# A change to a kernel

A Trainium2 kernel in raw Bass. Each change is traced through the code before it is run; then its result is given, and at the end why.

## The inputs

From the reference program:

~~~python
D_MODEL = 1024
BATCH = 1
SEQ = 1024
DEPTH = 1
CHUNK = 64
EPS = 1e-6
A_HEADS = 8
A_HEAD_DIM = 64
A_WIDTH = A_HEADS * A_HEAD_DIM
A_PAST_CHUNKS = 8
A_BAND = A_PAST_CHUNKS + 1
A_MAX_REL = 128
B_HEADS = 4
B_HEAD_DIM = 128
B_WIDTH = B_HEADS * B_HEAD_DIM
CONV_K = 4
FFN_HIDDEN = ((8 * D_MODEL + 3 * 256 - 1) // (3 * 256)) * 256
N_MOD = 6
IN_SIZES = (A_WIDTH, A_WIDTH, A_WIDTH, 3 * B_WIDTH, B_WIDTH, B_HEADS, B_HEADS, D_MODEL, D_MODEL)
IN_DIM = sum(IN_SIZES)
IN_SPLITS = tuple(int(s) for s in np.cumsum(IN_SIZES)[:-1])
kernel_name = "hybrid_chunk_attn_gated_deltanet_adaln"
_drawn_inputs = setup_inputs
def setup_inputs(seed: int = 0) -> dict:
    key = jax.random.key(seed)
    ks = jax.random.split(key, 18)
    f32 = jnp.float32
    def nrm(k, shape, scale):
        return jax.random.normal(k, shape, f32) * scale
    x = nrm(ks[0], (BATCH, SEQ, D_MODEL), 1.0)
    c = nrm(ks[1], (BATCH, D_MODEL), 1.0)
    w_ada = nrm(ks[2], (DEPTH, D_MODEL, N_MOD * D_MODEL), 0.5 * D_MODEL ** -0.5)
    b_ada = nrm(ks[3], (DEPTH, N_MOD * D_MODEL), 0.02)
    norm1_g = 1.0 + nrm(ks[4], (DEPTH, D_MODEL), 0.02)
    norm2_g = 1.0 + nrm(ks[5], (DEPTH, D_MODEL), 0.02)
    w_in = nrm(ks[6], (DEPTH, D_MODEL, IN_DIM), D_MODEL ** -0.5)
    rel_table = nrm(ks[7], (DEPTH, A_HEADS, 2 * A_MAX_REL + 1), 0.2)
    w_conv = nrm(ks[8], (DEPTH, CONV_K, 3 * B_WIDTH), CONV_K ** -0.5)
    a_log = jnp.log(jax.random.uniform(ks[9], (DEPTH, B_HEADS), f32, 1.0, 16.0))
    dt = jnp.exp(jax.random.uniform(ks[10], (DEPTH, B_HEADS), f32, math.log(1e-3), math.log(1e-1)))
    dt_bias = dt + jnp.log(-jnp.expm1(-dt))
    gdn_norm_g = 1.0 + nrm(ks[11], (DEPTH, B_HEAD_DIM), 0.02)
    w_branch_a = nrm(ks[12], (DEPTH, A_WIDTH, D_MODEL), A_WIDTH ** -0.5)
    w_branch_b = nrm(ks[13], (DEPTH, B_WIDTH, D_MODEL), B_WIDTH ** -0.5)
    w_out = nrm(ks[14], (DEPTH, D_MODEL, D_MODEL), D_MODEL ** -0.5)
    w_ffn_in = nrm(ks[15], (DEPTH, D_MODEL, 2 * FFN_HIDDEN), D_MODEL ** -0.5)
    w_ffn_out = nrm(ks[16], (DEPTH, FFN_HIDDEN, D_MODEL), FFN_HIDDEN ** -0.5)
    final_g = 1.0 + nrm(ks[17], (D_MODEL,), 0.02)
    return {"x": x, "c": c, "w_ada": w_ada, "b_ada": b_ada, "norm1_g": norm1_g,
            "norm2_g": norm2_g, "w_in": w_in, "rel_table": rel_table, "w_conv": w_conv,
            "a_log": a_log, "dt_bias": dt_bias, "gdn_norm_g": gdn_norm_g,
            "w_branch_a": w_branch_a, "w_branch_b": w_branch_b, "w_out": w_out,
            "w_ffn_in": w_ffn_in, "w_ffn_out": w_ffn_out, "final_g": final_g}
def setup_inputs(seed=0):
    import zlib
    import numpy as np
    out = dict(_drawn_inputs(seed))
    spreads = {}
    factors = {'b_ada': 3.085,
     'norm1_g': 8.0,
     'norm2_g': 8.0,
     'rel_table': 8.0,
     'a_log': 3.767,
     'gdn_norm_g': 8.0,
     'final_g': 2.881}
    for name, (base, spread) in spreads.items():
        noise = np.random.default_rng([zlib.crc32(name.encode()), seed]).standard_normal(out[name].shape)
        drawn = base * np.exp(spread * noise) if base else spread * noise
        out[name] = jnp.asarray(drawn.astype(out[name].dtype))
    for name, factor in factors.items():
        out[name] = (out[name] * factor).astype(out[name].dtype)
    return out
~~~

## The kernel

This version passes the check below. Parts that the changes do not touch are left out, as marked.

~~~python
from contextlib import ExitStack
import concourse.bass as bass
from concourse import mybir
F32 = mybir.dt.float32
F32R = mybir.dt.float32r
I32 = mybir.dt.int32
ALU = mybir.AluOpType
ACT = mybir.ActivationFunctionType
AX_X = mybir.AxisListType.X
P = 128
S = 1024
D = 1024
KT = D // P
NT = S // P
HALF = S // 2
# ... lines 16 to 19 left out
B_H, B_D = 4, 128
# ... lines 21 to 26 left out
BLK = 32
NBLK = B_H * (P // BLK)
# ... lines 29 to 38 left out
ADA_PER = 8
# ... lines 40 to 42 left out
    def __init__(self, eng, sem, base=0):
        self.eng, self.sem, self.base, self.n = eng, sem, base, 0
    def link(self, ins):
        ins.then_inc(self.sem, 1)
        self.n += 1
        self.eng.wait_ge(self.sem, self.base + self.n)
def bc(ap, n):
    return ap.unsqueeze(2).broadcast_to([ap.shape[0], ap.shape[1], n])
def bc_mid(ap, n):
    return ap.unsqueeze(1).broadcast_to([ap.shape[0], n, ap.shape[1]])
def heads(ap):
    return ap.rearrange("p (h c) -> p h c", h=B_H)
# ... lines 55 to 62 left out
def hybrid_layer(nc, x, c, w_ada, b_ada, norm1_g, norm2_g, w_in, rel_rev, w_conv, a_log, dt_bias,
                 gdn_norm_g, w_branch_a, w_branch_b, w_out, w_ffn_in, w_ffn_out, final_g, out):
    with ExitStack() as ctx:
        def sbin(stack, name, shape, dt=F32):
            return stack.enter_context(nc.sbuf_tensor(name, shape, dt))
# ... lines 68 to 71 left out
        def sem(name):
            return ctx.enter_context(nc.semaphore(name))
# ... lines 74 to 84 left out
        pk_d = dram("pk_d", [NT, P, 3, B_H * P])
        low_d = dram("low_d", [NT, NBLK, BLK, BLK])
# ... lines 87 to 96 left out
        incl = sb("incl", [P, P])
        after = sb("after", [P, P])
# ... lines 99 to 124 left out
        with ExitStack() as st0:
            adab = sbin(st0, "adab", [P, 2, KT, 512])
            asum = sbin(st0, "asum", [P, 2, 512])
            xr = sbin(st0, "xr", [P, 4, D])
# ... lines 129 to 133 left out
        with ExitStack() as st1:
            def b1(n):
# ... lines 136 to 147 stand in the diff
            tkq = sbin(st1, "tkq", [P, 2, NT, B_H])
            cj = sbin(st1, "cj", [P, NT, B_H])
            cr = sbin(st1, "cr", [P, NT, B_H])
# ... lines 151 to 157 left out
            with ExitStack() as stp:
                LB = sbin(stp, "LB", [P, BLK, BLK])
                Xi = sbin(stp, "Xi", [P, BLK, BLK])
                pr = sbin(stp, "pr", [P, BLK * BLK // 4])
                gk = sbin(stp, "gk", [P, 4, B_H, P])
                gm = sbin(stp, "gm", [P, 2, B_H * P])
# ... lines 164 to 172 left out
            om, on, ybst = b1("om"), b1("on"), b1("ybst")
            yast = sbin(st1, "yast", [P, S])
            a_raw = sbin(st1, "a_raw", [P, 2, KT, P])
# ... lines 176 to 187 left out
        with ExitStack() as st4:
            sbin(st4, "xT_kept", [P, KT, S])
            frow = sbin(st4, "frow", [P, NT, D])
            gbc = sbin(st4, "gbc", [P, D])
        with ExitStack() as pst:
            ps = [psin(pst, f"ps{n}", [P, S]) for n in range(2)]
            aS = psin(pst, "aS", [P, S])
            aT = psin(pst, "aT", [P, HALF])
            gps = psin(pst, "gps", [P, HALF])
# ... lines 197 to 216 left out
        ab_read, abT_mm, ab_abs, ab_exp, g_ready, gc_mm, eg_ready = (sem(n) for n in (
            "ab_read", "abT_mm", "ab_abs", "ab_exp", "g_ready", "gc_mm", "eg_ready"))
        gk_in = [sem(f"gk_in{n}") for n in range(4)]
        pre_mm = [sem("pre_mm0"), sem("pre_mm1")]
        pre_read = [sem("pre_read0"), sem("pre_read1")]
        pk_stored = [sem("pk_stored0"), sem("pk_stored1")]
        gv_in, xm_ready = sem("gv_in"), sem("xm_ready")
        gst_in, gdn_mm, gdn_read = sem("gst_in"), sem("gdn_mm"), sem("gdn_read")
        gm_ready, ssk_ready, cj_ready, cr_ready, nk_ready = (sem(n) for n in (
            "gm_ready", "ssk_ready", "cj_ready", "cr_ready", "nk_ready"))
        ec_ready, ct_ready, kd_ready, neg_ready, S_zero = (sem(n) for n in (
# ... lines 228 to 231 left out
        a_in = [sem("a_in0"), sem("a_in1")]
        asc_ready, adam_mm, ada_all = sem("asc_ready"), sem("adam_mm"), sem("ada_all")
# ... lines 234 to 253 left out
        D_CONV, D_A, D_B, D_M, D_O, D_F = 5, 13, 29, 45, 53, 61
        def raw_count(ds, i=0):
            return 16 * (ds // NR + 1) + 16 * i
        w_ada_v = w_ada.rearrange("(k p) c -> p k c", p=P)
        w_in_v = w_in.rearrange("(k p) c -> p k c", p=P)
        w_a_v = w_branch_a.rearrange("(k p) c -> p k c", p=P)
        w_b_v = w_branch_b.rearrange("(k p) c -> p k c", p=P)
        w_o_v = w_out.rearrange("(k p) c -> p k c", p=P)
# ... lines 262 to 269 stand in the diff
        TQ_AT = {(d, k): 4 * (d - 11) + k // 2 for d in (11, 12) for k in (0, 2, 4, 6)}
        def group(d):
# ... lines 272 to 278 left out
        def fifth(s):
            return ps[(D_B + s // 8 + 1) % 2][:, 0:P]
        def hd(t, h):
            return t[:, h * P:(h + 1) * P]
        def ext_skew(h):
            v = ext_d[bass.ds(h, 1), P - 1:P - 1 + P * (EXT - 1)]
            return v.rearrange("a (p n) -> (a p) n", n=EXT - 1)[:, 0:2 * P]
        def diagonal(t, d):
            return heads(t[d * BLK:(d + 1) * BLK, :])[:, :, d * BLK:(d + 1) * BLK]
        def diagonal_d(dram_t, t, d):
            return dram_t[bass.ds(t, 1)].rearrange("a (h d) i j -> (a d) i h j", h=B_H)[d]
# ... lines 290 to 293 left out
        def _(sp):
            def load_unit(ds, i, view, col):
                if ds >= NR:
                    sp.wait_ge(wlo_ready, ds - NR + 1 + 4 * i)
                sp.dma_start(w_raw[:, ds % NR], view[:, :, bass.ds(col, P)]).then_inc(raw_in[ds % NR], 16)
# ... lines 299 to 308 left out
            def load_ada(n):
                if n >= 2:
                    sp.wait_ge(mod_mm, n - 1)
                for e, col in enumerate((SH1 * P, SC1 * P)):
                    sp.dma_start(adab[:, n % 2, :, e * 256:(e + 1) * 256],
                                 w_ada_v[:, :, col + n * 256:col + (n + 1) * 256]).then_inc(ada_in[n % 2], 16)
# ... lines 315 to 319 left out
            for d in range(2):
                load_unit(d, 0, w_in_v, C_AB if d == 0 else C_QKVB + group(1) * P)
            sp.dma_start(rrow[:, :], rel_rev).then_inc(rel_in, 16)
            sp.dma_start(negA[:, :], bass.AP(a_log.tensor, 0, [[0, P], [1, B_H]])).then_inc(misc_in, 16)
            sp.dma_start(dtb[:, :], bass.AP(dt_bias.tensor, 0, [[0, P], [1, B_H]])).then_inc(misc_in, 16)
            for n in range(1, 4):
                load_ada(n)
            def load_pre(t, first):
                e = t % 2
                if first == 0:
                    sp.wait_ge(pre_mm[e], 12 + (t - 4) // 2 + 1 if t >= 4 else 12)
                elif t >= 4:
                    sp.wait_ge(pre_mm[e], 3 * ((t - 4) // 2 + 1))
                sp.dma_start(gk[:, t % 4], qkvb_d.rearrange("(g q) t -> q g t", q=P)[:, first:first + 4, t * P:(t + 1) * P])\
                    .then_inc(gk_in[t % 4], 16)
# ... lines 335 to 338 left out
            def store_pre(t):
                e = t % 2
# ... lines 341 to 349 stand in the diff
                    sp.wait_ge(xt_read, NT)
                    sp.dma_start(xT_d.rearrange("(k p) t -> p k t", p=P), xT0[:, :, :]).then_inc(xT_stored, 16)
# ... lines 352 to 354 left out
                if d == 8:
# ... lines 356 to 359 left out
                    for t in range(4):
                        load_pre(t, 4)
                if d >= 9:
                    pair = (2 * (d - 9), 2 * (d - 9) + 1)
                    if d <= 10:
                        for t in pair:
                            load_pre(t + 4, 4)
                    for t in pair:
                        store_pre(t)
            for e in range(2):
                sp.wait_ge(pk_stored[e], 80 * (NT // 2))
            sp.dma_start(LB[:, :, :].rearrange("p i j -> p (i j)"), low_d.rearrange("t b i j -> (t b) (i j)"))\
                .then_inc(low_in, 16)
            sp.wait_ge(est_stored[0], 16 * 4)
            sp.wait_ge(est_stored[1], 16 * 4)
# ... lines 375 to 383 stand in the diff
                    .then_inc(landed, 16)
            def after_step(t, q):
                value = sp.to_reg(t * NQ + q + 1 + LEAD)
# ... lines 387 to 392 left out
            def load_el(t):
                sp.dma_start(el[:, :, :], pk_d[bass.ds(t, 1)].rearrange("a p n c -> (a p) n c")[:, 1:3])\
# ... lines 395 to 401 left out
            def load_kd(t):
                sp.dma_start(kdr[:, :], pk_d[bass.ds(t, 1)].rearrange("a p n c -> (a p) n c")[:, 0])\
# ... lines 404 to 407 left out
            def load_inverse(t):
                for d in range(P // BLK):
                    sp.dma_start(diagonal(Um, d), diagonal_d(inv_d, t, d)).then_inc(inv_in, 16)
            def next_inverse(t):
                after_step(t, Q_U6)
# ... lines 413 to 429 stand in the diff
                    store_conv(12)
                    sp.wait_ge(conv_stored[0], 32)
                    sp.wait_ge(conv_stored[1], 32)
                    load_gst(0, slice(8, 12), gv_in)
                load_ada_columns(i, 2)
# ... lines 435 to 441 left out
                load_ada_columns(i, 3)
                next_gst(i)
                load_unit(D_A + 3, i, w_in_v, i * P + A_COLS[3])
                load_ada_columns(i, 4)
                next_el(i)
                load_ada_columns(i, 5)
                next_inverse(i)
                if last:
                    load_unit(D_B, 0, w_in_v, C_GA)
                else:
                    load_unit(D_A + 4, i, w_in_v, i * P + (P + C_QA))
                for a in (6, 7):
                    load_ada_columns(i, a)
                if last:
# ... lines 456 to 465 stand in the diff
            projection_a(3, last=True)
            def load_heads(i, e):
                sp.wait_ge(ast_free[e], i + LEAD)
                for n, base in enumerate((C_QA, C_KA, C_VA)):
# ... lines 470 to 484 stand in the diff
                    next_el(i + 4)
                    next_inverse(i + 4)
                    load_unit(D_B + 4, i, w_in_v, i * (2 * P) + (2 * P + C_GA))
                    load_unit(D_B + 5, i, w_in_v, i * (2 * P) + (3 * P + C_GA))
# ... lines 489 to 492 left out
            def load_merge_unit(ds, i):
                sp.wait_ge(wlo_ready, ds - NR + 1 + 4 * i)
                cols = bass.ds(i * (4 * P) + (ds - D_M) * P, P)
# ... lines 496 to 519 left out
            def load_gates(b):
# ... lines 521 to 523 left out
                for n, t in enumerate((ga_d, gb_d)):
                    sp.dma_start(gst2[:, n, :], t[bass.ds(b * P, P), :]).then_inc(gate_in, 16)
# ... lines 526 to 558 left out
            sp.dma_start(gbc[:, :], bass.AP(final_g.tensor, 0, [[0, P], [1, D]])).then_inc(gbc_in, 16)
# ... lines 560 to 564 left out
        def _(pool):
# ... lines 566 to 570 left out
            pool.memset(incl[:, :], 1.0).then_inc(pool_chain, 1)
# ... lines 572 to 578 left out
            pool.affine_select(out=incl[:, :], in_=incl[:, :], compare_op=ALU.is_ge, fill=0.0,
# ... lines 580 to 587 left out
            for n, b in enumerate((BLK, 2 * BLK)):
# ... lines 589 to 610 left out
            def masked_gates(t):
                e = t % 2
                if t >= 2:
                    pool.wait_ge(pre_mm[e], 3 * (t // 2) - 2)
                pool.tensor_tensor(heads(gm[:, e]), bc_mid(incl[:, :], B_H), bc(g[:, t, :], P), ALU.mult)\
                    .then_inc(gm_ready, 1)
# ... lines 617 to 631 stand in the diff
            pool.wait_ge(lo_ready, KT)
            pool.wait_ge(xT_stored, 16)
            pool.wait_ge(g_ready, 1)
            masked_gates(0)
            masked_gates(1)
            pool.memset(St[:, :], 0.0).then_inc(S_zero, 1)
            pool.memset(on[:, :], 0.0).then_inc(on_ready, 1)
            pool.memset(Um[:, :], 0.0).then_inc(xi_zero, 1)
            pool.memset(Xi[:, :, :], 0.0).then_inc(xi_zero, 1)
            pool.wait_ge(xi_zero, 2)
            pool.affine_select(out=Xi[:, :, :], in_=Xi[:, :, :], compare_op=ALU.not_equal, fill=1.0,
# ... lines 643 to 656 stand in the diff
                    part = pr[:, 0:m * n].rearrange("p (c r) -> p c r", c=m)
                    ch.link(pool.tensor_tensor(part, bc_mid(LB[:, j, j + 1:], m), Xi[:, 0:m, j:j + 1]
# ... lines 659 to 662 left out
                    else:
                        ins.then_inc(xi_ready, 1)
# ... lines 665 to 672 stand in the diff
                                   heads(ybst[:, :])).then_inc(yb_stored, 16)
                    pool.wait_ge(el_in, t * 16 + 16)
                    for n in range(2):
                        pool.tensor_tensor(heads(Ct[:, n, :]), heads(el[:, 1]), bc_mid(lvl[:, n, :], B_H),
                                           ALU.mult).then_inc(ct_ready, 1)
                    pool.wait_ge(yb_stored, t * 16 + 16)
                    pool.sem_inc(yb_free, 1)
                if q == Q_TV:
                    pool.wait_ge(nk_ready, 1)
                    pool.wait_ge(gdn_read, t * NQ + Q_TV + 1 + LEAD)
                    ch.link(pool.tensor_tensor(heads(vn[:, :]), heads(vn[:, :]),
                                               bc(nk[:, bass.ds(t, 1), :].rearrange("p a h -> p (a h)"), P), ALU.mult))
                    pool.tensor_tensor(Xm[:, :], Xm[:, :], vn[:, :], ALU.add).then_inc(xm_ready, 1)
            pool_base = ch.n
            LINKS_POOL = 1
# ... lines 688 to 694 stand in the diff
                store(D_A + 3, i, z_d[bass.ds(i * P, P), :])
                assert ch.n == LINKS_POOL
            pool_base += 4 * LINKS_POOL
# ... lines 698 to 704 stand in the diff
                wait_apart(pv_read, i * 16 + 16 + LEAD)
                pool.dma_start(ya_d[bass.ds(i * P, P), :], yast[:, :]).then_inc(ya_stored, 16)
                store(D_B + 3, i, gb_d[bass.ds(i * (2 * P) + P, P), :])
                pool.wait_ge(ya_stored, i * 16 + 16)
                pool.sem_inc(ya_free, 1)
            pool.wait_ge(gdn_read, NT * NQ + 1 + LEAD)
            pool.dma_start(yb_d.rearrange("(h q) t -> q h t", q=P)[:, :, S:S + P], heads(ybst[:, :]))\
                .then_inc(yb_stored, 16)
        @block.tensor
        def _(pe):
            for s in (adam_mm, ast_free[0], ast_free[1], gdn_mm, o_mm):
                pe.sem_inc(s, LEAD)
            def dense_k(ds, k, dst, hi, lo, first, last):
                for n, (wt, at) in enumerate(((w_hi, hi), (w_hi, lo), (w_lo, hi))):
                    for h in range(2):
                        cols = slice(h * HALF, (h + 1) * HALF)
                        ins = pe.matmul(dst[:, cols], wt[:, ds % 2, k, :], at[:, cols],
                                        start=(first and n == 0), stop=(last and n == 2))
# ... lines 723 to 746 left out
            pe.transpose(gps[:, 0:n], vrow[:, :], ident[0:n, 0:n]).then_inc(vecT_mm, 1)
# ... lines 748 to 789 left out
            def pre_step(t, q):
                e = t % 2
                bank = (gps, aT)[e]
                pe.wait_ge(pre_read[e], 3 * (t // 2) + q)
# ... lines 794 to 804 left out
            def query_step(t):
                e = t % 2
                pe.wait_ge(pre_read[e], 12 + t // 2)
# ... lines 808 to 825 left out
            for e in range(2):
                pe.wait_ge(pre_read[e], 16)
            pe.wait_ge(S_zero, 1)
            def gdn_step(t, q, order=None):
                order = q if order is None else order
                pe.wait_ge(gdn_read, t * NQ + order + LEAD)
# ... lines 832 to 835 left out
                elif q == Q_TV:
                    pe.wait_ge(gv_in, t * 16 + 16)
                    for h in range(B_H):
                        ins = pe.transpose(hd(gps, h), gst[:, 8 + h, :], ident[:, :])
                elif q in (Q_QS, Q_KS):
                    for h in range(B_H):
                        ins = pe.matmul(hd(gps, h), gst[:, (0 if q == Q_QS else 4) + h, :], hd(St, h),
                                        start=True, stop=True)
                elif q == Q_GQ:
                    pe.wait_ge(gst_in, t * 16 + 16)
                    for h in range(B_H):
                        ins = pe.matmul(hd(gps, h), gst[:, 4 + h, :], gst[:, h, :], start=True, stop=True)
                elif q == Q_T0:
                    pe.wait_ge(inv_in, t * 64 + 64)
                    for h in range(B_H):
                        ins = pe.transpose(hd(gps, h), hd(Um, h), ident[:, :])
                elif q == Q_Y5:
                    pe.wait_ge(ct_ready, t * 2 + 1)
                    for h in range(B_H):
                        ins = pe.matmul(hd(gps, h), Ct[:, 0, h * P:(h + 1) * P], hd(Tm, h), start=True, stop=True)
                elif q == Q_U6:
                    for h in range(B_H):
                        ins = pe.matmul(hd(gps, h), hd(Tm, h), hd(Um, h), start=True, stop=True)
                elif q == Q_Z:
                    pe.wait_ge(xm_ready, t + 1)
                    for h in range(B_H):
                        ins = pe.matmul(hd(gps, h), hd(Uf, h), hd(Xm, h), start=True, stop=True)
                elif q == Q_W:
                    pe.wait_ge(ct_ready, t * 2 + 2)
                    for h in range(B_H):
                        ins = pe.matmul(hd(gps, h), Ct[:, 1, h * P:(h + 1) * P], hd(zt, h), start=True, stop=True)
                elif q == Q_V:
                    for h in range(B_H):
                        ins = pe.matmul(hd(gps, h), hd(Uf, h), hd(Tm, h), start=True, stop=True)
                elif q == Q_AY:
                    for h in range(B_H):
                        ins = pe.matmul(hd(gps, h), hd(At, h), hd(ym, h), start=True, stop=True)
                elif q == Q_KY:
                    pe.wait_ge(kd_in, t * 16 + 16)
                    for h in range(B_H):
                        ins = pe.matmul(hd(gps, h), hd(kdr, h), hd(ym, h), start=True, stop=True)
# ... lines 877 to 884 stand in the diff
                        pe.wait_ge(asc_ready, i * ADA_PER + a + 3)
                        pe.matmul(aS[:, bass.ds(i * ADA_PER + a, 1)], asc[:, a % 2, :], ones[:, 0:1],
                                  start=True, stop=True).then_inc(adam_mm, 1)
            def attention_slot(i, s):
                for m in range(16):
# ... lines 890 to 892 left out
                    if s == SC_AT[m + 1] + 1:
                        pe.wait_ge(at_read, i * 18 + at_index(m=m) + 1 + LEAD)
                        for kt in range(nk_):
                            ins = pe.matmul(aT[0:A_D, 0:P], V[:, e, qt - nk_ + 1 + kt, :],
                                            PT[:, kt * P:(kt + 1) * P], start=(kt == 0), stop=(kt == nk_ - 1))
                        ins.then_inc(pv_mm, 1)
                    if s == SC_AT[m + 1]:
# ... lines 900 to 902 left out
                        if nk_ == BAND:
                            pe.wait_ge(est_ready, D_B + s // 8 - 1 + 4 * i)
                        for kt in range(nk_):
                            dst = aT[:, kt * P:(kt + 1) * P] if kt < 4 else fifth(s)
# ... lines 907 to 924 left out
                for e in range(2):
                    if s == VT_AT[e]:
# ... lines 927 to 934 left out
                        for kt in range(NT):
                            ins = pe.transpose(aT[:, kt * A_D:(kt + 1) * A_D], ast[rows, 2, kt * P:(kt + 1) * P],
                                               ident[rows, rows])
                        ins.then_inc(at_mm, 1)
# ... lines 939 to 946 stand in the diff
            pe.wait_ge(pair_free, 2)
# ... lines 948 to 974 left out
            def dense_half(ds, h, k, dst):
                for n, (wt, at) in enumerate(((w_hi, act_hi), (w_hi, act_lo), (w_lo, act_hi))):
# ... lines 977 to 979 left out
            def half_sums(h):
                pe.wait_ge(sqs_ready, 6 + h)
                for n, src in enumerate((tmp[:, :], est[:, 1, :])):
# ... lines 983 to 1078 left out
        def _(act):
            for s in (gdn_read, exp_ready, pv_read, at_read):
                act.sem_inc(s, LEAD)
            def split_hi(ds, i=0):
# ... lines 1083 to 1085 left out
                act.activation(w_hi[:, ds % 2], w_raw[:, ds % NR], ACT.Copy).then_inc(whi_ready, 1)
            act.wait_ge(vecT_mm, 1)
            act.activation(vT[:, :], gps[:, 0:V_ROWS], ACT.Copy).then_inc(vecT_ready, 1)
            act.wait_ge(vecT_ready, 1)
            act.activation(cth[:, :], vT[:, V_C:V_C + 8], ACT.Tanh, scale=0.5).then_inc(act_chain, 1)
            act.activation(wcT[:, :], gps[:, V_ROWS:V_ROWS + 48], ACT.Copy, scale=0.5).then_inc(vecT_ready, 1)
            act.activation(ngh[:, :], vT[:, V_NG:V_NG + 1], ACT.Copy, scale=0.5).then_inc(act_chain, 1)
            for t in range(NT):
# ... lines 1094 to 1096 left out
                act.activation(tmp[:, :], xr[:, t % 4, :], ACT.Square, accum_out=ss[:, t:t + 1])\
                    .then_inc(ss_ready, 1)
            def ada_rows(n):
                act.wait_ge(ada_in[n % 2], 32 * (n // 2 + 1))
                for k in (5, 6):
                    act.activation(adab[:, n % 2, k, :], adab[:, n % 2, k, :], ACT.Copy, scale=cs[:, k:k + 1])\
# ... lines 1103 to 1106 left out
            act.activation(negA[:, :], negA[:, :], ACT.Exp).then_inc(act_chain, 1)
# ... lines 1108 to 1114 left out
                    act.activation(act_hi[:, k, :], est[:, k % 2, :], ACT.Identity,
                                   bias=modT[:, SH1 + k:SH1 + k + 1]).then_inc(hi_ready, 1)
# ... lines 1117 to 1136 stand in the diff
                act.wait_ge(pre_mm[e], 12 + t // 2 + 1)
                if t:
                    act.wait_ge(pre_read[1 - e], 12 + (t - 1) // 2 + 1)
                else:
                    act.wait_ge(ssk_ready, 4 * NT)
                for h in range(B_H):
                    ins = act.activation(hd(junk, h), hd((gps, aT)[e], h), ACT.Square,
                                         accum_out=ssq[:, 1, t, h:h + 1])
                ins.then_inc(pre_read[e], 1)
            def evac_conv(ds, i, col, beside=lambda: None):
# ... lines 1147 to 1153 left out
                act.activation(est[:, ds % 2, :], ps[ds % 2][:, :], ACT.Copy, scale=col).then_inc(tap_ready, 1)
# ... lines 1155 to 1158 left out
            for d in range(D_CONV):
                if d == 0:
                    split_hi(2)
                    act.wait_ge(lo_ready, KT)
                    act.activation(est[0:8, 0, :], ps[0][0:8, :], ACT.Copy).then_inc(ab_read, 1)
# ... lines 1164 to 1167 left out
                if d == 3:
                    act.wait_ge(ab_abs, 1)
                    act.activation(eab[:, :, :], eab[:, :, :], ACT.Exp, scale=-1.0).then_inc(ab_exp, 1)
            act.wait_ge(gc_mm, 1)
            act.activation(eg[:, :, :, :].rearrange("p a t h -> p (a t h)"), aS[:, HALF:HALF + 96], ACT.Exp)\
# ... lines 1173 to 1191 left out
            for e in range(2):
                act.wait_ge(pre_read[e], 16)
            def gdn_read_act(t, q, order=None):
                dst = {Q_TV: vn, Q_T0: Tm, Q_Y5: Tm, Q_Z: zt, Q_W: Tm}.get(q)
                if dst is not None:
                    act.wait_ge(gdn_mm, t * NQ + q + 1 + LEAD)
                    act.activation(dst[:, :], gps[:, :], ACT.Copy).then_inc(gdn_read, 1)
                if q == Q_TO:
                    act.wait_ge(gdn_mm, t * NQ + (q if order is None else order) + 1 + LEAD)
                    act.wait_ge(yb_free, t + LEAD)
                    act.activation(ybst[:, :], gps[:, :], ACT.Copy, scale=ngh[:, :]).then_inc(gdn_read, 1)
                if q == Q_KY:
                    act.wait_ge(gdn_read, t * NQ + Q_AY + 1 + LEAD)
                    for h in range(B_H):
                        act.activation(hd(junk, h), hd(om, h), ACT.Square, accum_out=sso[:, h:h + 1])\
                            .then_inc(sso_ready, 1)
            def evac(ds, i, kind):
# ... lines 1209 to 1212 left out
                else:
                    act.wait_ge(conv_stored[ds % 2], 32)
                    act.wait_ge(est_stored[ds % 2], 16 * ((ds - 1) // 2 - 2) + 32 * i)
                    if kind == "copy":
                        act.activation(est[:, ds % 2, :], ps[ds % 2][:, :], ACT.Copy).then_inc(est_ready, 1)
# ... lines 1218 to 1220 left out
                split_hi(ds + 2, i)
            with act.Fori(0, 4) as i:
# ... lines 1223 to 1230 stand in the diff
                    e, qt = divmod(m, NT)
                    w = min(BAND, qt + 1) * P
                    if s == SC_AT[m + 1] + 1:
# ... lines 1234 to 1236 left out
                        act.activation(yast[e * A_D:(e + 1) * A_D, qt * P:(qt + 1) * P], aT[0:A_D, 0:P],
                                       ACT.Copy).then_inc(pv_read, 1)
                    if s == SC_AT[m + 1]:
                        act.wait_ge(at_mm, i * 18 + at_index(m=m) + 1)
                        ins = act.activation(PT[:, 0:min(w, 512)], aT[:, 0:min(w, 512)], ACT.Copy)
                        if w > 512:
                            ins = act.activation(PT[:, 512:w], fifth(s), ACT.Copy)
                        ins.then_inc(at_read, 1)
                for e in range(2):
                    if s == VT_AT[e]:
                        act.wait_ge(at_mm, i * 18 + at_index(e=e) + 1)
                        act.activation(V[:, e].rearrange("p a b -> p (a b)"), aT[:, :], ACT.Copy)\
                            .then_inc(at_read, 1)
            def exp_act(i, s):
                for m in range(16):
                    if s == SC_AT[m]:
                        w = min(BAND, m % NT + 1) * P
                        act.wait_ge(negm_ready, i * 16 + m + 1)
                        act.activation(Pm[:, 0:w], aS[:, 0:w], ACT.Exp, scale=SCALE, bias=negm[:, m % 2:m % 2 + 1],
                                       accum_out=psm[:, m % 2:m % 2 + 1]).then_inc(exp_ready, 1)
# ... lines 1257 to 1264 stand in the diff
                attention_act(i, 32)
                evac(D_B + 3, i, "tanh")
            gdn_read_act(NT, Q_TO, 0)
            def squares(norm, b):
                if b >= 3:
                    act.wait_ge(sqs_ready, 7 * norm + b - 2)
                act.activation(tmp[:, :] if b == 0 else est[:, b % 2, :], xT[:, b, :], ACT.Square)\
                    .then_inc(sq_ready, 1)
            for k in range(8):
# ... lines 1274 to 1276 left out
                act.activation(y_hi[:, k, :], yst[:, (k + 1) % 4, :], ACT.Copy).then_inc(yhi_ready, 1)
            for b in range(8):
                split_hi(D_M + b + 2)
                act.wait_ge(merged_ready, b + 1)
                act.activation(act_hi[:, b, :], est[:, b % 2, :], ACT.Copy).then_inc(mhi_ready, 1)
# ... lines 1282 to 1285 left out
            def half_squares(b, h):
                act.wait_ge(sqs_ready, b - 2)
                act.wait_ge(x2_ready, b + 1 + 2 * h)
                act.activation(est[:, b % 2, half(h)], xT[:, b, half(h)], ACT.Square)\
# ... lines 1290 to 1306 left out
            def ffn_hidden(n, i, ahead=True):
# ... lines 1308 to 1317 left out
                act.activation(h_hi[:, (n // 2) % 2, n % 2, :], est[:, 1, :], ACT.Copy).then_inc(hhi_ready, 1)
            def split_o(p, i):
                for e in range(2):
                    act.wait_ge(o_in[e], 16 * (p + 1) + 32 * i)
                    act.wait_ge(o_mm, 8 * p + 16 * i + LEAD)
                    act.activation(o_hi[:, e, :], f_raw[:, e, :], ACT.Copy).then_inc(ohi_ready, 1)
# ... lines 1324 to 1339 left out
        def _(dve):
            dve.sem_inc(bias_free, LEAD)
            dve.sem_inc(asc_ready, 2)
# ... lines 1343 to 1372 left out
            dve.tensor_tensor(dg0, bc_mid(ident[:, :], NT), bc(rr[:, :], P), ALU.mult).then_inc(diag_ready, 1)
# ... lines 1374 to 1387 left out
            for n in range(4):
# ... lines 1389 to 1392 left out
                dve.tensor_tensor(both(modT[:, 0:16])[:, :, two], both(gps[:, 0:16])[:, :, two],
# ... lines 1394 to 1403 left out
            def pre_scales(t):
                dve.wait_ge(ssk_ready, 4 * t + 4)
                ch.link(dve.tensor_scalar(vkq[:, 0, t, :], ssq[:, 0, t, :], EPS, None, ALU.add))
                ch.link(dve.reciprocal(cr[:, t, :], vkq[:, 0, t, :]))
                dve.tensor_tensor(cj[:, t, :], cr[:, t, :], beta[:, t, :], ALU.mult).then_inc(cj_ready, 1)
                dve.wait_ge(cj_ready, t + 1)
                dve.tensor_tensor(cr[:, t, :], cj[:, t, :], eg[:, 1, t, :], ALU.mult).then_inc(cr_ready, 1)
            def pre_lower(t):
# ... lines 1412 to 1420 stand in the diff
                e, q = est[:, ds % 2, :], ps[ds % 2]
                for s, w in zip((1, 2, 3), taps):
# ... lines 1423 to 1430 left out
            for d in range(D_CONV):
# ... lines 1432 to 1435 left out
                if d == 2:
                    dve.wait_ge(abT_mm, 1)
                    dve.wait_ge(misc_in, 32)
                    ch.link(dve.tensor_copy(ab[:, :, :], gps[:, 0:64].rearrange("p (t h) -> p t h", t=NT)))
                    ch.link(dve.tensor_tensor(ab[:, :, 4:8], ab[:, :, 4:8], bc_mid(dtb[:, :], NT), ALU.add))
# ... lines 1441 to 1473 left out
            for d in range(D_CONV, D_A):
                if d == D_A - 1:
                    for e in range(2):
                        dve.wait_ge(pre_read[e], 16)
# ... lines 1478 to 1491 left out
            def gdn_dve(t, q):
                done = t * NQ + q + 1
                if q == Q_QS:
                    dve.wait_ge(gdn_mm, done + LEAD)
                    dve.tensor_tensor(heads(om[:, :]), heads(gps[:, :]), bc(by_head(eg[:, 0], t), P), ALU.mult)\
                        .then_inc(gdn_read, 1)
                if q == Q_GQ:
                    dve.wait_ge(gdn_mm, done + LEAD)
                    dve.wait_ge(el_in, t * 16 + 16)
                    dve.tensor_tensor(At[:, :], gps[:, :], el[:, 0], ALU.mult).then_inc(gdn_read, 1)
                if q == Q_KS:
                    dve.wait_ge(gdn_mm, done + LEAD)
                    dve.tensor_tensor(heads(Xm[:, :]), heads(gps[:, :]), bc(by_head(neg_egc, t), P), ALU.mult)\
                        .then_inc(gdn_read, 1)
                if q == Q_U6:
                    dve.wait_ge(gdn_mm, done + LEAD)
                    dve.tensor_tensor(Uf[:, :], Um[:, :], gps[:, :], ALU.subtract).then_inc(gdn_read, 1)
                if q == Q_V:
                    dve.wait_ge(gdn_mm, done + LEAD)
                    dve.tensor_tensor(ym[:, :], zt[:, :], gps[:, :], ALU.subtract).then_inc(gdn_read, 1)
                if q == Q_AY:
                    dve.wait_ge(gdn_mm, done + LEAD)
                    dve.tensor_tensor(om[:, :], om[:, :], gps[:, :], ALU.add).then_inc(gdn_read, 1)
                if q == Q_KY:
                    dve.wait_ge(gdn_mm, done + LEAD)
                    for h in range(B_H):
                        ins = dve.scalar_tensor_tensor(hd(St, h), hd(St, h), by_head(eg[:, 2], t)[:, h:h + 1],
                                                       hd(gps, h), ALU.mult, ALU.add)
                    ins.then_inc(gdn_read, 1)
            def gdn_out(t):
# ... lines 1522 to 1527 left out
                dve.tensor_tensor(heads(on[:, :]), heads(om[:, :]), bc(ro[:, :], P), ALU.mult).then_inc(on_ready, 1)
            def ada_unit(i, a):
                dve.wait_ge(a_in[a % 2], i * (16 * ADA_PER // 2) + 16 * (a // 2 + 1))
                ch.link(dve.tensor_tensor(a_raw[:, a % 2], a_raw[:, a % 2], bc(cs[:, :], P), ALU.mult))
                dve.wait_ge(adam_mm, i * ADA_PER + max(a - 1, 0) + LEAD)
                dve.tensor_reduce(asc[:, a % 2, :], a_raw[:, a % 2].rearrange("p k c -> p c k"), AX_X, ALU.add)\
                    .then_inc(asc_ready, 1)
            LINKS_GDN = 3 + RSQRT_LINKS + 1
            LINKS_A = LINKS_GDN + ADA_PER
# ... lines 1537 to 1544 stand in the diff
                        ada_unit(i, s // 4)
                gdn_out(i)
# ... lines 1547 to 1554 left out
            dve.wait_ge(adam_mm, 4 * ADA_PER + LEAD)
# ... lines 1556 to 1585 left out
            with dve.Fori(0, 4) as i:
# ... lines 1587 to 1589 left out
                for s in range(32):
                    for m in range(16):
                        if SC_AT[m] == s - 1:
                            normalise(i, m)
# ... lines 1594 to 1601 stand in the diff
                split_lo(D_B + 5, i)
                assert ch.n == LINKS_B, (ch.n, LINKS_B)
# ... lines 1604 to 1607 left out
            dve.wait_ge(gdn_read, NT * NQ + 1 + LEAD)
# ... lines 1609 to 1790 left out
~~~

## The check

Each version is built for the chip and then run in the instruction-level simulator with its race detector on. The run must end, and the outputs must be finite and agree with the reference within bounds. A version can fail by a data race, a semaphore race, a deadlock, NaN or inf, wrong values, a read of memory that it has not written, or a refusal by the build. The simulator fills memory that was never written with NaN and refuses most reads of bytes that still belong to an earlier tile.

## Change 1, to the kernel above

~~~diff
--- before.py
+++ after.py
@@ -136,12 +136,11 @@
                 return sbin(st1, n, [P, B_H * P])
             gst = sbin(st1, "gst", [P, 12, P])
             with ExitStack() as stp:
-                pk = sbin(stp, "pk", [P, 2, 3, B_H * P])
-            vn, At, Tm, Uf, zt, ym = (b1(n) for n in ("vn", "At", "Tm", "Uf", "zt", "ym"))
-            kdr = b1("kdr")
+                pk = sbin(stp, "pk", [P, 4, 3, B_H * P])
+            vn, At, Tm, Uf, zt, ym, Xm, kdr = (b1(n) for n in ("vn", "At", "Tm", "Uf", "zt", "ym", "Xm", "kdr"))
             el = sbin(st1, "el", [P, 2, B_H * P])
-            Um, Xm, St, junk = (b1(n) for n in ("Um", "Xm", "St", "junk"))
             Ct = sbin(st1, "Ct", [P, 2, B_H * P])
+            Um, St, junk = (b1(n) for n in ("Um", "St", "junk"))
             ssq = sbin(st1, "ssq", [P, 2, NT, B_H])
             vkq = sbin(st1, "vkq", [P, 2, NT, B_H])
             rkq = sbin(st1, "rkq", [P, 2, NT, B_H])
@@ -262,8 +261,8 @@
         w_f_v = w_ffn_in.rearrange("(k p) c -> p k c", p=P)
         (Q_TO, Q_GQ, Q_QS, Q_KS, Q_TV, Q_T0, Q_Y5, Q_U6, Q_Z, Q_W, Q_V, Q_AY, Q_KY) = range(13)
         NQ = 13
-        GSLOT = [1, 3, 5, 7, 9, 11, 13, 15, 18, 20, 22, 24, 26]
-        Q_AT = {s: q for q, s in enumerate(GSLOT)}
+        Q_AT_A = {4 + 2 * q: q for q in range(NQ)}
+        Q_AT_B = {2 + 2 * q: q for q in range(NQ)}
         P_D, P_TK, P_GK = range(3)
         PRE_AT = {0: (P_D, 0), 1: (P_D, 1), 2: (P_TK, 0), 3: (P_TK, 1), 5: (P_GK, 0), 6: (P_GK, 1)}
         D_PRE = 6
@@ -341,9 +340,9 @@
                 sp.wait_ge(ec_ready, t + 1)
                 sp.wait_ge(kd_ready, t + 1)
                 sp.wait_ge(pre_read[e], 3 * (t // 2) + 3)
-                sp.dma_start(pk_d[t], pk[:, e]).then_inc(pk_stored[e], 16)
+                sp.dma_start(pk_d[t], pk[:, t % 4]).then_inc(pk_stored[e], 16)
                 for d in range(P // BLK):
-                    sp.dma_start(diagonal_d(low_d, t, d), diagonal(pk[:, e, 2], d)).then_inc(pk_stored[e], 16)
+                    sp.dma_start(diagonal_d(low_d, t, d), diagonal(pk[:, t % 4, 2], d)).then_inc(pk_stored[e], 16)
             for d in range(2, D_A):
                 load_unit(d, 0, w_in_v, C_QKVB + group(d) * P)
                 if d == 5:
@@ -375,9 +374,17 @@
             for t in range(4):
                 load_pre(t, 0)
             store_conv(9)
+            def load_ada_columns(i, a):
+                sp.wait_ge(asc_ready, i * ADA_PER + a + 1)
+                sp.dma_start(a_raw[:, a % 2], w_ada_v[:, :, bass.ds(i * (ADA_PER * P) + (2 * D + a * P), P)])\
+                    .then_inc(a_in[a % 2], 16)
             load_unit(D_A, 0, w_in_v, C_QA)
+            for a in (0, 1):
+                load_ada_columns(0, a)
+            for t in (4, 5):
+                load_pre(t, 0)
             store_conv(10)
-            for t in range(4, NT):
+            for t in (6, 7):
                 load_pre(t, 0)
             def load_gst(t, groups, landed):
                 sp.dma_start(gst[:, groups], qkvb_d.rearrange("(g q) t -> q g t", q=P)[:, groups, bass.ds(t * P, P)])\
@@ -413,17 +420,11 @@
                 load_inverse(t + 1)
             A_COLS = (C_QA, C_KA, C_VA, C_Z)
             B_COLS = (C_GA, C_GA + P, C_GB, C_GB + P)
-            def load_ada_columns(i, a):
-                sp.wait_ge(asc_ready, i * ADA_PER + a + 1)
-                sp.dma_start(a_raw[:, a % 2], w_ada_v[:, :, bass.ds(i * (ADA_PER * P) + (2 * D + a * P), P)])\
-                    .then_inc(a_in[a % 2], 16)
             load_gst(0, slice(0, 8), gst_in)
             load_el(0)
             load_kd(0)
             store_conv(11)
             load_unit(D_A + 1, 0, w_in_v, C_KA)
-            for a in (0, 1):
-                load_ada_columns(0, a)
             def projection_a(i, first=False, last=False):
                 load_unit(D_A + 2, i, w_in_v, i * P + A_COLS[2])
                 if first:
@@ -456,10 +457,11 @@
                     load_unit(D_B + 1, 0, w_in_v, C_GA + P)
                 else:
                     load_unit(D_A + 5, i, w_in_v, i * P + (P + C_KA))
+                if not last:
+                    load_ada_columns(i + 1, 0)
                 next_kd(i)
                 if not last:
-                    for a in (0, 1):
-                        load_ada_columns(i + 1, a)
+                    load_ada_columns(i + 1, 1)
             projection_a(0, first=True)
             with sp.Fori(1, 3) as i:
                 projection_a(i)
@@ -470,15 +472,15 @@
                     sp.dma_start(ast[e * A_D:(e + 1) * A_D, n, :], qkva_d[bass.ds(i * P + (base + e * A_D), A_D), :])\
                         .then_inc(ast_in[e], 16)
             def projection_b(i, last):
-                load_unit(D_B + 2, i, w_in_v, i * (2 * P) + B_COLS[2])
-                load_unit(D_B + 3, i, w_in_v, i * (2 * P) + B_COLS[3])
                 sp.wait_ge(est_stored[0], 16 * 11)
                 sp.wait_ge(est_stored[1], 16 * 12)
                 load_heads(i, 0)
+                load_unit(D_B + 2, i, w_in_v, i * (2 * P) + B_COLS[2])
                 sp.wait_ge(ext_stored, 16)
                 sp.wait_ge(bias_free, i + LEAD)
                 for e in range(2):
                     sp.dma_start(bias[:, e, :], ext_skew(i * 2 + e)).then_inc(bias_in, 16)
+                load_unit(D_B + 3, i, w_in_v, i * (2 * P) + B_COLS[3])
                 load_heads(i, 1)
                 if not last:
                     next_gst(i + 4)
@@ -617,15 +619,15 @@
             def causal(t):
                 e = t % 2
                 pool.wait_ge(pre_read[e], 3 * (t // 2) + 1)
-                ch.link(pool.tensor_tensor(heads(pk[:, e, 1]), heads(pk[:, e, 1]), bc_mid(incl[:, :], B_H), ALU.mult))
+                ch.link(pool.tensor_tensor(heads(pk[:, t % 4, 1]), heads(pk[:, t % 4, 1]), bc_mid(incl[:, :], B_H), ALU.mult))
             def scaled(t):
                 e = t % 2
                 pool.wait_ge(cj_ready, t + 1)
-                pool.tensor_tensor(heads(pk[:, e, 1]), heads(pk[:, e, 1]), bc(cj[:, t, :], P), ALU.mult)\
+                pool.tensor_tensor(heads(pk[:, t % 4, 1]), heads(pk[:, t % 4, 1]), bc(cj[:, t, :], P), ALU.mult)\
                     .then_inc(ec_ready, 1)
                 pool.wait_ge(pre_read[e], 3 * (t // 2) + 2)
                 pool.wait_ge(cr_ready, t + 1)
-                pool.tensor_tensor(heads(pk[:, e, 0]), heads(pk[:, e, 0]), bc(cr[:, t, :], P), ALU.mult)\
+                pool.tensor_tensor(heads(pk[:, t % 4, 0]), heads(pk[:, t % 4, 0]), bc(cr[:, t, :], P), ALU.mult)\
                     .then_inc(kd_ready, 1)
             for d in range(1, 5):
                 store_conv(d)
@@ -643,14 +645,13 @@
                                base=0, pattern=[[-1, BLK], [1, BLK]], channel_multiplier=0).then_inc(xi_zero, 1)
             for d in range(D_PRE, D_PRE + 4):
                 a = 2 * (d - D_PRE)
-                causal(a)
-                causal(a + 1)
+                for t in (a, a + 1):
+                    causal(t)
+                    if t + 2 < NT:
+                        masked_gates(t + 2)
                 scaled(a)
                 store_conv(d - 1)
                 scaled(a + 1)
-                if a + 2 < NT:
-                    masked_gates(a + 2)
-                    masked_gates(a + 3)
             def solve(columns):
                 for j in columns:
                     n, m = BLK - 1 - j, j + 1
@@ -665,8 +666,7 @@
             pool.wait_ge(xi_zero, 3)
             pool.wait_ge(low_in, 16)
             solve(range(BLK - 1))
-            def gdn_slot(t, s):
-                q = Q_AT.get(s)
+            def gdn_slot(t, q):
                 if q == Q_TO:
                     wait_apart(gdn_read, t * NQ + Q_TO + 1 + LEAD)
                     pool.dma_start(yb_d.rearrange("(h q) t -> q h t", q=P)[:, :, bass.ds(t * P, P)],
@@ -688,7 +688,7 @@
             with pool.Fori(0, 4) as i:
                 ch = Chain(pool, pool_chain, i * LINKS_POOL + pool_base)
                 for s in range(32):
-                    gdn_slot(i, s)
+                    gdn_slot(i, Q_AT_A.get(s))
                     if s in (13, 21, 29):
                         j = s // 8 - 1
                         store(D_A + j, i, qkva_d[bass.ds(i * P + j * A_W, P), :])
@@ -698,7 +698,7 @@
             with pool.Fori(0, 4) as i:
                 ch = Chain(pool, pool_chain, i * LINKS_POOL + pool_base)
                 for s in range(32):
-                    gdn_slot(i + 4, s)
+                    gdn_slot(i + 4, Q_AT_B.get(s))
                     if s in (13, 21, 29):
                         j = s // 8 - 1
                         store(D_B + j, i, (ga_d, ga_d, gb_d)[j][bass.ds(i * (2 * P) + (0, P, 0)[j], P), :])
@@ -877,8 +877,8 @@
                 ins.then_inc(gdn_mm, 1)
             with pe.Fori(0, 4) as i:
                 for s in range(32):
-                    if s in Q_AT:
-                        gdn_step(i, Q_AT[s])
+                    if s in Q_AT_A:
+                        gdn_step(i, Q_AT_A[s])
                     unit_k(D_A + s // 8, i, s % 8, ps[(D_A + s // 8) % 2])
                     if s % 4 == 3:
                         a = s // 4
@@ -939,8 +939,8 @@
             with pe.Fori(0, 4) as i:
                 for s in range(32):
                     attention_slot(i, s)
-                    if s in Q_AT:
-                        gdn_step(i + 4, Q_AT[s])
+                    if s in Q_AT_B:
+                        gdn_step(i + 4, Q_AT_B[s])
                     unit_k(D_B + s // 8, i, s % 8, ps[(D_B + s // 8) % 2])
                 attention_slot(i, 32)
             gdn_step(NT, Q_TO, 0)
@@ -1117,20 +1117,20 @@
             def pre_decay(t):
                 e = t % 2
                 act.wait_ge(pre_mm[e], 3 * (t // 2) + 1)
-                if t >= 2:
-                    act.wait_ge(pk_stored[e], 80 * (t // 2))
-                act.activation(pk[:, e, 1], (gps, aT)[e][:, :], ACT.Exp).then_inc(pre_read[e], 1)
+                if t >= 4:
+                    act.wait_ge(pk_stored[e], 80 * (t // 2 - 1))
+                act.activation(pk[:, t % 4, 1], (gps, aT)[e][:, :], ACT.Exp).then_inc(pre_read[e], 1)
             def pre_keys(t):
                 e = t % 2
                 act.wait_ge(pre_mm[e], 3 * (t // 2) + 2)
-                act.activation(pk[:, e, 0], (gps, aT)[e][:, :], ACT.Copy).then_inc(pre_read[e], 1)
+                act.activation(pk[:, t % 4, 0], (gps, aT)[e][:, :], ACT.Copy).then_inc(pre_read[e], 1)
             def pre_squares(t):
                 e = t % 2
                 act.wait_ge(pre_read[e], 3 * (t // 2) + 2)
                 if t:
                     act.wait_ge(ssk_ready, 4 * t)
                 for h in range(B_H):
-                    act.activation(hd(junk, h), hd(pk[:, e, 0], h), ACT.Square, accum_out=ssq[:, 0, t, h:h + 1])\
+                    act.activation(hd(junk, h), hd(pk[:, t % 4, 0], h), ACT.Square, accum_out=ssq[:, 0, t, h:h + 1])\
                         .then_inc(ssk_ready, 1)
             def query_squares(t):
                 e = t % 2
@@ -1223,8 +1223,8 @@
                 for s in range(32):
                     if s % 8 == 0 and s:
                         evac(D_A + s // 8 - 1, i, "copy")
-                    if s in Q_AT:
-                        gdn_read_act(i, Q_AT[s])
+                    if s in Q_AT_A:
+                        gdn_read_act(i, Q_AT_A[s])
                 evac(D_A + 3, i, "z")
             def attention_act(i, s):
                 for m in range(16):
@@ -1257,8 +1257,8 @@
             with act.Fori(0, 4) as i:
                 for s in range(32):
                     attention_act(i, s)
-                    if s in Q_AT:
-                        gdn_read_act(i + 4, Q_AT[s])
+                    if s in Q_AT_B:
+                        gdn_read_act(i + 4, Q_AT_B[s])
                     exp_act(i, s)
                     if s % 8 == 0 and s:
                         evac(D_B + s // 8 - 1, i, "tanh")
@@ -1412,9 +1412,9 @@
                 e = t % 2
                 dve.wait_ge(pre_mm[e], 3 * (t // 2) + 3)
                 dve.wait_ge(ec_ready, t + 1)
-                if t >= 2:
-                    dve.wait_ge(pk_stored[e], 80 * (t // 2))
-                dve.tensor_tensor(pk[:, e, 2], (gps, aT)[e][:, :], pk[:, e, 1], ALU.mult).then_inc(pre_read[e], 1)
+                if t >= 4:
+                    dve.wait_ge(pk_stored[e], 80 * (t // 2 - 1))
+                dve.tensor_tensor(pk[:, t % 4, 2], (gps, aT)[e][:, :], pk[:, t % 4, 1], ALU.mult).then_inc(pre_read[e], 1)
             def conv(ds, i, taps):
                 split_lo(ds + 2, i)
                 dve.wait_ge(tap_ready, ds + 4 * i)
@@ -1537,8 +1537,8 @@
             with dve.Fori(0, 4) as i:
                 ch = Chain(dve, vec_chain, i * LINKS_A + base)
                 for s in range(32):
-                    if s in Q_AT:
-                        gdn_dve(i, Q_AT[s])
+                    if s in Q_AT_A:
+                        gdn_dve(i, Q_AT_A[s])
                     if s % 8 == 0 and s:
                         split_lo(D_A + s // 8 + 1, i)
                     if s % 4 == 1:
@@ -1594,8 +1594,8 @@
                     for m in range(16):
                         if SC_AT[m] == s:
                             scores_dve(i, m)
-                    if s in Q_AT:
-                        gdn_dve(i + 4, Q_AT[s])
+                    if s in Q_AT_B:
+                        gdn_dve(i + 4, Q_AT_B[s])
                     if s % 8 == 0 and s:
                         split_lo(D_B + s // 8 + 1, i)
                 gdn_out(i + 4)
~~~

### Trace

1. Hunks in order.
- Layout: `pk` goes from 2 to 4 slots. `Xm, kdr, el, Ct` move under it; `Um, St, junk` move behind.
- `Q_AT` and `GSLOT` become `Q_AT_A` (4+2q) and `Q_AT_B` (2+2q).
- `store_pre` reads `pk[:, t % 4]`; `pk_stored[e]` stays.
- SP: `load_ada_columns(0, 0..1)` and `load_pre(4)`, `load_pre(5)` move ahead of `store_conv(10)`.
- SP: `load_ada_columns(i + 1, 0)` moves ahead of `next_kd`; in `projection_b`, `load_heads(i, 0)` and the bias loads interleave with the unit loads.
- Pool: `causal` and `scaled` use `t % 4`; `masked_gates(t + 2)` follows each `causal(t)`.
- Gdn slots are renamed on Pool, PE, ACT and DVE.
- ACT `pre_decay` and DVE `pre_lower`: `t >= 2` with `80 * (t // 2)` becomes `t >= 4` with `80 * (t // 2 - 1)`.

2. Layout in bytes per partition. A `b1` is 4·128·4 = 2048. The old `pk` was 12288, covered by six `b1` tensors. The new `pk` is 24576: eight `b1` (16384), `el` (4096) and `Ct` (4096) cover exactly that. `Um`, `St`, `junk` follow, ending where the old group ended (36864 from the base of st1). No growth.

3. Do `Um`, `St` or `junk`, used during the pre phase, touch `pk`? They start at byte 30720, where `pk` ends (6144 + 24576). `St` and `junk` now sit on the old `asum` bytes. Pool's memsets come after `pool.wait_ge(lo_ready, KT)`, and act_hi for k = 7 takes its bias from column 7 of `modT`, which comes from the last ada round, so `asum` is finished. ACT's `junk` writes follow the pre steps, later still. That is clear.

4. Who first writes `el`, `kdr`, `Ct`, `Xm` over the `pk` bytes? `load_el(0)` and `load_kd(0)` are issued by SP after `sp.wait_ge(pk_stored[e], 80 * (NT // 2))`, which is 320 on each parity, the full total, so every store has read its slot. `Ct` follows `el_in`. `Xm` is first written at `Q_KS`, downstream of `gst_in`, also issued after that wait. The computing engines' `pk` accesses precede each store through `ec_ready`, `kd_ready` and `pre_read`. Ordered.

5. Does the early `a_raw` load hit `gk` or `LB`? The allocations on lines 164 to 172 are left out. `on`, allocated before `a_raw`, is memset while `gm` is live and before `LB` is loaded, which suggests this group lies beyond the second `stp`. The printed lines give no fault. `asc_ready` starts at 2, so a = 0 and 1 pass their waits of 1 and 2.

6. Can `load_pre(4)`, `load_pre(5)` before `store_conv(10)` hang? They wait for `pre_mm[0]` and `pre_mm[1]` at 13, that is `query_step(0)` and `query_step(1)`, which `TQ_AT` puts in d = 11 at k = 0 and k = 2. `query_step` waits only for `pre_read[e]` at 12 among the printed waits, and `gk` slots 0 and 1 were requested earlier. Unit 11 was loaded in the earlier loop. The est slot of conv 10 is next needed for d = 12. No cycle.

7. Phase A on SP. `load_ada_columns(i + 1, 0)` needs `asc_ready` 8i+9, reached by `ada_unit(i, 6)` at s = 25. `next_kd` is hidden; if it follows KY, that is now s = 28. `load_ada_columns(i + 1, 1)` needs `ada_unit(i, 7)` at s = 29. These are monotone. TV lands at 12, U6 at 18 and Z at 20; Pool's Xm add comes at its slot 12, before its store at 13. Phase B: TV 10, KY 26, all below 32. In `projection_b` the units D_B+2 and D_B+3 wait behind `ast_free` and `bias_free` counts that belong to the previous trip. No cycle appears.

8. `masked_gates(t + 2)` after `causal(t)`: `causal` waits for `pre_read[e]`, which ACT raises after `pre_mm[e]`, so PE has read `gm[:, e]`. Its own wait, for t = 2 `pre_mm[0] >= 1`, agrees. The order of `gm_ready` by t is kept.

9. Now the four-slot `pk` with two semaphores. `store_pre(t)` adds five DMAs × 16 = 80 to `pk_stored[t % 2]`. Parity 0 receives t = 0, 2, 4, 6. Question: what does `pk_stored[0] >= 80` prove at t = 4? It must prove that the store of t = 0 is done, because slot 0 is rewritten.
- Before the change, ACT's `pre_decay(2)` waited for 80 before anything of t = 2 existed. `store_pre(2)` waits for `ec_ready` 3, which depends on that `pre_decay`. So t = 0's 80 had arrived before t = 2's first increment could start.
- After the change, `pre_decay(2)` and `pre_lower(2)` skip the wait. The path to `store_pre(2)` is `pre_mm`, `pre_read`, `ec_ready`, `kd_ready`: none carries `pk_stored`. `store_pre`'s body is wholly printed, with no wait on its earlier DMAs. In the d = 9 and d = 10 trips SP also runs `load_unit` and `load_pre(t + 4, 4)`, whose printed waits are `wlo_ready` and `pre_mm`.

10. Both stores can therefore be in flight on `pk_stored[0]`: ten DMAs, 160 increments, with a wait at 80. Is SP's issue order enough? The Trainium skill's DMA page says completion is not FIFO per issuing engine, and that with two DMAs in flight on one semaphore a wait can be filled by the later one's early engine completions; it asks for one semaphore per in-flight slot. So 64 from t = 0 plus 16 from t = 2 meets 80 while a t = 0 DMA still reads slot 0. Parity 1 has the same for t = 1 and 3.

11. Do later trips recover? t = 6 waits for 160, meant for t = 0 and t = 2, while `store_pre(4)` can add its own 80: same defect. The printed `gk_in` has one semaphore per slot, four of them; `pk_stored` was left at two. The final wait of 320 is a full total and sound.

12. Consequence: ACT's `activation(pk[:, 0, 1], ...)` for t = 4 may overwrite bytes that the store of t = 0 still reads. That would also be a data race, but it arises through the ambiguous wait, met first as a semaphore hazard.

13. Weighing: layout, slots and SP order close, subject to hidden lines such as 352 to 354. The one fault is `pk_stored[e] >= 80 * (t // 2 - 1)`, which increments from two unordered stores can meet, on the code's structure whatever the timing. The forecast is a semaphore race reported at `pre_decay(4)` or `pre_lower(4)`, with a data race on `pk` the next likeliest report.

Verdict before the run: it fails with a semaphore race (chance of passing: 14 in 100).

### Result

The version failed with a semaphore race.

~~~text
SemaphoreRace: Activation (I-6288) waits for semaphore $163 pk_stored0 >= 80, which can be met by SP (I-122) (incremented it to 16), SP (I-123) (incremented it to 32), SP (I-124) (incremented it to 48), SP (I-125) (incremented it to 64), SP (I-126) (incremented it to 80) and also by SP (I-144) (incremented it to 96), SP (I-145) (incremented it to 112), SP (I-146) (incremented it to 128), SP (I-147) (incremented it to 144), SP (I-148) (incremented it to 160): on hardware the wait may pass after either.
~~~

## Trying a fix

Steps 9 to 11 found this: SP I-122 to I-126 are the store of t = 0, I-144 to I-148 that of t = 2, and Activation I-6288 is `pre_decay(4)` at `pk_stored0 >= 80`. Holding each store behind its parity's earlier total also covers `pre_lower`, without new semaphores.

~~~diff
--- before.py
+++ after.py
@@ -341,4 +341,6 @@
                 sp.wait_ge(kd_ready, t + 1)
                 sp.wait_ge(pre_read[e], 3 * (t // 2) + 3)
+                if t >= 2:
+                    sp.wait_ge(pk_stored[e], 80 * (t // 2))
                 sp.dma_start(pk_d[t], pk[:, t % 4]).then_inc(pk_stored[e], 16)
                 for d in range(P // BLK):
~~~

Increments of store t now come after all earlier ones of its parity, so 80 and 160 each have one meaning on ACT and DVE. The new SP wait needs only DMAs already issued, so it adds no cycle, and the final 320 stands. `pk` keeps four slots and computing may still run ahead. What remains is a second fault that this one hid, in the moved layout, the early `a_raw` loads or left-out lines; that is less likely than a pass. Chance of passing: 77 in 100.

The patched version passed the check.

The run confirms that the SP wait removes the reported race and that no further fault shows in the simulator; the patched version was not run on a chip. It cures the fault but orders more than needed: two successive stores of one parity use different slots, and may now no longer overlap, and whatever SP issues next waits with them. The four slots and the later waits in `pre_decay` and `pre_lower` stay.

## Why change 1 failed

A wait for a count proves one store only if every increment it does not count is ordered after the wait or after the increments it counts. Before the change, `pre_decay(2)` gave that order: it waited for 80 itself, and `store_pre(2)` waits for `ec_ready` 3, downstream of it.

The DMA skill page states the hazard of two DMAs in flight on one semaphore. A chip could overwrite a slot still being read; not run.

The trace in hindsight. The forecast was right. Step 9 decided it, by asking what 80 proves at t = 4, and step 10 added the skill page's rule; both decide it rightly, as does step 11's extension to the wait for 160. One phrase of step 9 is too wide: before the change, `pre_decay(2)` waited for `pre_mm[0]` at 4 ahead of its wait for 80, so work of t = 2 outside `pk` could already exist. What the wait for 80 held back was everything of t = 2 in `pk`, and with it the store.

Recounted: `pk` 2·1536·4 = 12288 and 4·1536·4 = 24576; eight `b1` 16384 plus 4096 plus 4096 make 24576; five DMAs make 80, ten make 160.

Step 5 rested partly on the left-out allocations and step 7 on the hidden `next_kd`; the run of the patched version shows no fault in either, for the simulator only. Step 12's overwrite is a consequence of the same wait. In the patched version 80 can be reached only by the store of t = 0, so that overwrite is closed too.

To carry over. When a buffer gains slots and its reuse wait moves to a later trip, check that the count can still be reached only by the increments it is meant to count: the dropped early wait may have been what kept two DMAs from being in flight on it.
